# A change to a kernel

A Trainium2 kernel in Tile for eight cores. Each change is traced through the code before it is run; then its result is given, and at the end why.

## The inputs

From the reference program:

~~~python
D_MODEL = 1024
BATCH = 1
SEQ = 256
DEPTH = 2
DEC_BATCH = 1
DEC_SEQ = 2048
PAST_LEN = 512
GRID_W = 64
N_MIXERS = 2
N_CONV_LAYERS = (DEPTH + 1) // 2
N_NA_LAYERS = DEPTH // 2
CONV_WIDTH = D_MODEL
CONV_K = 31
N_HEADS = 16
HEAD_DIM = D_MODEL // N_HEADS
NA_WIDTH = N_HEADS * HEAD_DIM
NA_ROW_WIN = 8
NA_COL_WIN = 16
Q_BLOCK = 128
EPS = 1e-6
NEG_INF = -1e30
kernel_name = 'hybrid_conv_natten_prefix_dit_step'
_drawn_inputs = setup_float32
def setup_float32(seed: int = 0) -> dict:
    key = jax.random.key(0)
    ks = jax.random.split(key, 20)
    f32 = jnp.float32
    nrm = lambda k, shape, s: jax.random.normal(k, shape, f32) * s
    return {
        'x_prompt': nrm(ks[0], (BATCH, SEQ, D_MODEL), 1.0),
        'x_sample': nrm(ks[1], (DEC_BATCH, DEC_SEQ, D_MODEL), 1.0),
        'c': nrm(ks[2], (DEC_BATCH, D_MODEL), 1.0),
        'cache_k': nrm(ks[3], (DEC_BATCH, N_NA_LAYERS, PAST_LEN, N_HEADS, HEAD_DIM), 1.0),
        'cache_v': nrm(ks[4], (DEC_BATCH, N_NA_LAYERS, PAST_LEN, N_HEADS, HEAD_DIM), 1.0),
        'c_ctx': nrm(ks[5], (D_MODEL,), 1.0),
        'norm_g': 1.0 + nrm(ks[6], (DEPTH, D_MODEL), 0.02),
        'ada_w': nrm(ks[7], (DEPTH, D_MODEL, 3 * D_MODEL), 0.5 * D_MODEL ** -0.5),
        'ada_b': nrm(ks[8], (DEPTH, 3 * D_MODEL), 0.02),
        'conv_w_in': nrm(ks[9], (N_CONV_LAYERS, D_MODEL, 3 * CONV_WIDTH), D_MODEL ** -0.5),
        'conv_dw_w': nrm(ks[10], (N_CONV_LAYERS, CONV_K, CONV_WIDTH), CONV_K ** -0.5),
        'conv_dw_b': nrm(ks[11], (N_CONV_LAYERS, CONV_WIDTH), 0.02),
        'conv_ln_g': 1.0 + nrm(ks[12], (N_CONV_LAYERS, CONV_WIDTH), 0.02),
        'conv_ln_b': nrm(ks[13], (N_CONV_LAYERS, CONV_WIDTH), 0.02),
        'conv_w_out': nrm(ks[14], (N_CONV_LAYERS, CONV_WIDTH, D_MODEL), CONV_WIDTH ** -0.5),
        'na_w_in': nrm(ks[15], (N_NA_LAYERS, D_MODEL, 4 * NA_WIDTH), D_MODEL ** -0.5),
        'na_rpb': nrm(ks[16], (N_NA_LAYERS, N_HEADS, 2 * NA_ROW_WIN - 1, 2 * NA_COL_WIN - 1), 0.1),
        'na_w_out': nrm(ks[17], (N_NA_LAYERS, NA_WIDTH, D_MODEL), NA_WIDTH ** -0.5),
        'final_g': 1.0 + nrm(ks[18], (D_MODEL,), 0.02),
    }
def setup_float32(seed=0):
    import zlib
    import numpy as np
    out = dict(_drawn_inputs(seed))
    spreads = {}
    factors = {'cache_k': 5.229,
     'cache_v': 4.376,
     'norm_g': 2.965,
     'conv_dw_b': 8.0,
     'conv_ln_g': 8.0,
     'conv_ln_b': 8.0,
     'na_rpb': 64.0,
     'final_g': 8.202}
    for name, (base, spread) in spreads.items():
        noise = np.random.default_rng([zlib.crc32(name.encode()), seed]).standard_normal(out[name].shape)
        drawn = base * np.exp(spread * noise) if base else spread * noise
        out[name] = __import__('jax').numpy.asarray(drawn.astype(out[name].dtype))
    for name, factor in factors.items():
        out[name] = (out[name] * factor).astype(out[name].dtype)
    return out
def setup_inputs():
    return {k: jnp.asarray(v).astype(jnp.bfloat16) for k, v in setup_float32(0).items()}
~~~

## The kernel

This version passes the check below. Parts that the changes do not touch are left out, as marked.

~~~python
import ml_dtypes
import numpy as np
import concourse.bass as bass
from concourse import mybir
from concourse.libnrt import PhysicalAddress, logical_to_physical_core_id
from concourse.kernels.custom_comms.operand import get_peer_info
BF = mybir.dt.bfloat16
F32 = mybir.dt.float32
I32 = mybir.dt.int32
AF = mybir.ActivationFunctionType
OP = mybir.AluOpType
AX = mybir.AxisListType
CORES = ("core_a", "core_b", "hbm")
GROUPS = [list(range(8))]
EPS = 1e-6
XW = 352
CW = 320
TW = 288
ND = [12] * 7 + [6]
RT = [(0, 11), (4, 15), (12, 15), (20, 12)]
RTYPE = [0, 1, 1, 2]
TY_ROW = [(4, 11), (0, 15), (0, 12)]
COL0 = [0, 8, 24, 32]
TY_COL = [16, 8, 0]
CTYPE = [0, 1, 1, 2]
TYOFF = {}
# ... lines 27 to 31 left out
BTOT = _o
def input_shard_spec():
    return {
        "cache_k": (None, None, None, CORES, None),
        "cache_v": (None, None, None, CORES, None),
        "na_rpb": (None, CORES, None, None),
        "ada_w": (None, None, CORES),
        "ada_b": (None, CORES),
    }
def _mask_table():
# ... lines 42 to 44 left out
    for a in range(3):
        rt = reps_r[a]
        k0 = RT[rt][0]
        for b in range(3):
            nr = RT[rt][1]
            j = reps_c[b]
            nr = (nr + 3) // 4 * 4
            blk = np.full((8, 16, nr, 32), -1e30, np.float32)
            for qr in range(8):
                r = rt * 8 + qr
# ... lines 55 to 61 left out
            o = TYOFF[(a, b)]
            m[:, o:o + nr * 32] = blk.reshape(128, nr * 32)
    return m
def kernel(tc, ins, outs):
    nc = tc.nc
    V, S, T, G, SY = nc.vector, nc.scalar, nc.tensor, nc.gpsimd, nc.sync
    pid = nc.partition_id()
    ident_d = nc.inline_tensor(np.eye(128, dtype=ml_dtypes.bfloat16), name="c_ident")
    identf_d = nc.inline_tensor(np.eye(48, dtype=np.float32), name="c_identf")
    mask_d = nc.inline_tensor(_mask_table().astype(ml_dtypes.bfloat16), name="c_mask")
    edge = np.ones((8, 128, 2), np.float32)
    edge[0, :, 0] = 0
# ... lines 74 to 77 left out
    with st_all:
        P = st_all.enter_context(tc.tile_pool(name="persist", bufs=1))
        pss = ExitStack()
        PSX = [pss.enter_context(tc.tile_pool(name="ps", bufs=8, space=bass.MemoryType.PSUM, reuse_waits="tile"))]
        def ps(shape, dt=F32, name="ps"):
            return PSX[0].tile(shape, dt, name=name, tag="ps")
        x1T = P.tile([128, 8, TW], F32, name="x1T")
        AD = [P.tile([128, 2, 24], F32, name=f"AD{l}") for l in range(2)]
        GS = [P.tile([128, 2, 8], F32, name=f"GS{l}") for l in range(2)]
        vecs = P.tile([128, 48], F32, name="vecs")
        wnq = P.tile([128, 8, 4, 128], BF, name="wnq")
        h1 = [P.tile([128, 8, w], BF, name=f"h1{i}") for i, w in enumerate((128, 160))]
        OWN = [(0, 128), (128, 288)]
        ident = P.tile([128, 128], BF, name="ident")
        identf = P.tile([48, 48], F32, name="identf")
        ones = P.tile([128, 128], BF, name="ones")
        kcl = P.tile([128, 4, 128], BF, name="kcl")
        vc = P.tile([128, 4, 2, 65], BF, name="vc")
        edget = P.tile([128, 2], F32, name="edget")
        epst = P.tile([128, 1], F32, name="epst")
        warm2 = P.tile([128, 1], F32, name="warm2")
        l0s = ExitStack()
        L0 = l0s.enter_context(tc.tile_pool(name="l0", bufs=1))
        es = ExitStack()
        E = es.enter_context(tc.tile_pool(name="early", bufs=1))
        PE, DVE, ACT, SP = (mybir.EngineType.PE, mybir.EngineType.DVE, mybir.EngineType.Activation, mybir.EngineType.SP)
# ... lines 104 to 109 left out
        warm = E.tile([128, 1], F32, name="warm")
        cst = E.tile([16, 128], BF, name="cst")
        rowW = E.tile([124, 2, 128], BF, name="rowW")
        rowA = E.tile([48, 128], BF, name="rowA")
        adab = E.tile([2, 2, 384], BF, name="adab")
        xa = E.tile([128, 3, 1024], BF, name="xa")
        xn0 = E.tile([128, 3, 1024], BF, name="xn0")
        ssq = E.tile([128, 3], F32, name="ssq")
        csl = E.tile([16, 128], BF, name="csl")
        cT = E.tile([128, 2, 8], BF, name="cT")
        ag48 = [E.tile([48, 128], F32, name=f"ag48{l}") for l in range(2)]
        wdw = L0.tile([128, 248], F32, name="wdw")
        wdwb = L0.tile([128, 248], BF, name="wdwb")
        xT = L0.tile([128, 8, XW], BF, name="xT")
        xh = L0.tile([128, 8, XW], BF, name="xh")
        dg = [L0.tile([128, 31 - ND[m], 128], BF, name=f"dg{m}") for m in range(8)]
        adaw, agat = [], []
        def load_adaw(l):
            adaw.append(E.tile([128, 8, 384], BF, name="adaw", tag="adaw", bufs=1))
            SY.dma_start(out=adaw[l][:], in_=ins["ada_w"][l, :, :].rearrange("(k p) n -> p k n", p=128))
        def ada_rows(l):
            pa = ps([2, 384], name="pa")
            for k in range(8):
                T.matmul(pa[:], lhsT=cT[:, :, k], rhs=adaw[l][:, k, :], start=(k == 0), stop=(k == 7))
            return pa
        def ada_send(l, pa):
            arow = E.tile([2, 384], F32, name="arow", tag="arow", bufs=1)
            agat.append(E.tile([2, 8, 384], F32, name="agat", tag="agat", bufs=1))
            V.tensor_tensor(out=arow[:], in0=pa[:], in1=adab[:, l, :], op=OP.add)
            with tc.collective(replica_groups=GROUPS, shared_outs=[agat[l][:]], sems=1) as cc:
                inc = cc.remote_dma_broadcast_einops(agat[l][:], arow[:], remote_sem=cc.sems[0], repeat="R p f -> S p R f")
                cc.wait_inc(cc.sems[0], inc, acquire=[agat[l][:]])
        def ada_recv(l):
            for s in range(2):
                SY.dma_start(out=ag48[l][s * 24:(s + 1) * 24, :],
                             in_=agat[l][s:s + 1, :, :].rearrange("s r (m c) -> s (r m) c", c=128))
        def ada_params(l):
            pp = ps([128, 48], name="pp")
            T.matmul(pp[:], lhsT=ag48[l][:], rhs=identf[:], start=True, stop=True)
            V.tensor_copy(out=AD[l][:].rearrange("p a b -> p (a b)"), in_=pp[:])
            for s in range(2):
                V.scalar_tensor_tensor(out=GS[l][:, s, :], in0=AD[l][:, s, 8:16], scalar=1.0,
                                       in1=vecs[:, l * 8:(l + 1) * 8], op0=OP.add, op1=OP.mult)
        def diag_v(m, i0, i1):
            t0 = ND[m]
            wsl = wdwb[:, :].rearrange("p (t k) -> p t k", k=8)[:, t0 + i0:t0 + i1, m]
            V.tensor_tensor(out=dg[m][:, i0:i1, :], in0=ident[:].unsqueeze(1).to_broadcast([128, i1 - i0, 128]),
                            in1=wsl.unsqueeze(2).to_broadcast([128, i1 - i0, 128]), op=OP.mult)
        def diag_s(m, i0, i1):
            for i in range(i0, i1):
                t = ND[m] + i
                S.activation(out=dg[m][:, i, :], in_=ident[:], func=AF.Copy, scale=wdw[:, t * 8 + m:t * 8 + m + 1])
        def xpose(src, t):
            w = 128 if t < 2 else 96
            px = ps([128, 8, 128], BF, name="px")
            for k in range(8):
                T.transpose(px[:, k, 0:w], src[0:w, t, k * 128:(k + 1) * 128], ident[0:w, 0:w])
            return px
        with tc.manual_schedule(engines={PE, DVE, ACT, SP}):
            SY.dma_start(out=cst[0:8, :], in_=ins["c"].rearrange("o (k p) -> (o k) p", p=128))
            S.dma_start(out=cst[8:16, :], in_=ins["c_ctx"].rearrange("(k p) -> k p", p=128))
            S.dma_start(out=ident[:], in_=ident_d[:, :])
# ... lines 172 to 176 left out
            G.memset(xa[96:128, 2, :], 0.0)
            SY.dma_start(out=xa[:, 0:2, :], in_=xs[0, bass.ds(pid * 256, 256), :].rearrange("(t p) d -> p t d", p=128))
            SY.dma_start(out=xa[0:16, 2, :], in_=xs[0, bass.ds(pl * 256 + 240, 16), :])
            S.dma_start(out=xa[16:32, 2, :], in_=xs[0, bass.ds(pr * 256, 16), :])
            SY.dma_start(out=xa[32:48, 2, :], in_=xp[0, bass.ds(pl * 32 + 16, 16), :])
            S.dma_start(out=xa[48:80, 2, :], in_=xp[0, bass.ds(pid * 32, 32), :])
            SY.dma_start(out=xa[80:96, 2, :], in_=xp[0, bass.ds(pr * 32, 16), :])
            G.dma_start(out=rowA[0:16, :], in_=ins["norm_g"].rearrange("l (k p) -> (l k) p", p=128))
            for i, nm in enumerate(["conv_dw_b", "conv_ln_g", "conv_ln_b"]):
# ... lines 186 to 188 left out
            wa = L0.tile([128, 8, 1024], BF, name="wa", tag="w", bufs=3)
            wb = L0.tile([128, 8, 1024], BF, name="wb", tag="w", bufs=3)
            SY.dma_start(out=wb[:, :, 0:512], in_=wsrc[:, :, 1024:1536])
            V.memset(warm[:], 0.0)
            V.memset(ones[:], 1.0 / 1024)
# ... lines 194 to 209 left out
            ada_recv(0)
            SY.dma_start(out=wa[:, :, 0:512], in_=wsrc[:, :, 0:512])
            SY.dma_start(out=wb[:, :, 512:1024], in_=wsrc[:, :, 1536:2048])
            SY.dma_start(out=wa[:, :, 512:1024], in_=wsrc[:, :, 512:1024])
            load_adaw(1)
            wz = L0.tile([128, 8, 1024], BF, name="wz", tag="w", bufs=3)
            SY.dma_start(out=wz[:], in_=wsrc[:, :, 2048:3072])
            SY.dma_start(out=kcl[:], in_=ins["cache_k"][0, 0].rearrange("(a p) h d -> p a (h d)", p=128))
            G.memset(vc[:, :, :, 64:65], 1.0)
            for h in range(2):
                SY.dma_start(out=vc[:, :, h, 0:64], in_=ins["cache_v"][0, 0, :, h, :].rearrange("(a p) d -> p a d", p=128))
            V.tensor_tensor_reduce(out=xn0[:, 1, :], in0=xa[:, 1, :], in1=xa[:, 1, :], scale=1.0, scalar=0.0, op0=OP.mult, op1=OP.add,
                                   accum_out=ssq[:, 1:2])
            for t in (0, 2):
# ... lines 224 to 240 left out
            for k in range(8):
                for s, (a, b) in enumerate([(0, 288), (288, 352)]):
# ... lines 243 to 245 left out
                    else:
                        V.tensor_scalar(out=h0[:, k, a:b], in0=xh[:, k, a:b], scalar1=GS[0][:, s, k:k + 1],
                                        scalar2=AD[0][:, s, k:k + 1], op0=OP.mult, op1=OP.add)
            for a, e in [(0, 0), (272, 1), (288, 0), (336, 1)]:
                V.tensor_scalar_mul(h0[:, :, a:a + 16], h0[:, :, a:a + 16], edget[:, e:e + 1])
# ... lines 251 to 257 left out
        u = L0.tile([128, 8, XW], BF, name="u")
        v = L0.tile([128, 8, CW], BF, name="v")
        zs = L0.tile([128, 8, CW], BF, name="zs")
        vq = L0.tile([128, 8, CW], BF, name="vq")
        pcs, accs = {}, {}
        def ab(m):
            pa_ = ps([128, XW], name="pa_")
            pb_ = ps([128, XW], name="pb_")
            for k in range(8):
                T.matmul(pb_[:], lhsT=wb[:, k, m * 128:(m + 1) * 128], rhs=h0[:, k, :], start=(k == 0), stop=(k == 7))
            for k in range(8):
                T.matmul(pa_[:], lhsT=wa[:, k, m * 128:(m + 1) * 128], rhs=h0[:, k, :], start=(k == 0), stop=(k == 7))
            sg = L0.tile([128, XW], F32, name="sg", tag="sg", bufs=2)
            S.activation(out=sg[:], in_=pb_[:], func=AF.Tanh, scale=0.5)
            V.scalar_tensor_tensor(out=u[:, m, :], in0=sg[:], scalar=1.0, in1=pa_[:], op0=OP.add, op1=OP.mult)
        def conv(m):
            pc = ps([128, CW], name="pc")
            pcs[m] = pc
            for i, t in enumerate(range(ND[m], 31)):
                T.matmul(pc[:], lhsT=dg[m][:, i, :], rhs=u[:, m, 1 + t:1 + t + CW], start=(t == ND[m]), stop=(t == 30))
        def tap(m, t):
            if t == 0:
                accs[m] = L0.tile([128, CW], F32, name="acc", tag="acc", bufs=3)
                V.tensor_scalar(out=accs[m][:], in0=u[:, m, 1:1 + CW], scalar1=wdw[:, m:m + 1], scalar2=vecs[:, 16 + m:17 + m],
                                op0=OP.mult, op1=OP.add)
            else:
                V.scalar_tensor_tensor(out=accs[m][:], in0=u[:, m, 1 + t:1 + t + CW], scalar=wdw[:, t * 8 + m:t * 8 + m + 1],
                                       in1=accs[m][:], op0=OP.mult, op1=OP.add)
        def taps(m):
            for i in range(6):
                if m > 0:
                    tap(m - 1, 6 + i)
                if m < 8:
                    tap(m, i)
        def vfin(m):
            V.tensor_tensor(out=v[:, m, :], in0=pcs[m][:], in1=accs[m][:], op=OP.add)
        def vsq(m):
            S.activation(out=vq[:, m, :], in_=v[:, m, :], func=AF.Square)
        def diag_g(m, i0, i1):
            for i in range(i0, i1):
                t = ND[m] + i
                G.tensor_scalar_mul(dg[m][:, i, :], ident[:], wdw[:, t * 8 + m:t * 8 + m + 1])
        def stats(k):
            T.matmul(pmu[:], lhsT=ones[:], rhs=v[:, k, :], start=(k == 0), stop=(k == 7))
            T.matmul(pms[:], lhsT=ones[:], rhs=vq[:, k, :], start=(k == 0), stop=(k == 7))
        mu = L0.tile([128, CW], F32, name="mu")
        mu2 = rs1 = None
        r1t = L0.tile([128, TW], F32, name="r1t")
        sq1 = vq
        t2 = u
        HALF = [((0, 128), [(0, 0, 128, 0, 16)]),
                ((128, CW), [(0, 0, 128, 128, 144), (1, 160, 192, 256, 304)])]
        pzs, t1s, pos, xns = {}, {}, {}, {}
        def zmm(hf, m0, nm):
            a, b = HALF[hf][0]
            pz = ps([128, nm, b - a], name="pz")
            for i in range(nm):
                for k in range(8):
                    T.matmul(pz[:, i, :], lhsT=wz[:, k, (m0 + i) * 128:(m0 + i + 1) * 128], rhs=h0[:, k, 16 + a:16 + b],
                             start=(k == 0), stop=(k == 7))
            pzs[(hf, m0)] = (pz, nm)
        def zsil(hf, m0):
            a, b = HALF[hf][0]
            pz, nm = pzs.pop((hf, m0))
            S.activation(out=zs[:, m0:m0 + nm, a:b], in_=pz[:], func=AF.Silu)
        def ln_sub(hf, k0):
            a, b = HALF[hf][0]
            t1 = L0.tile([128, 4, b - a], F32, name="t1", tag=f"t1{hf}", bufs=2)
            t1s[(hf, k0)] = t1
            V.tensor_tensor(out=t1[:], in0=v[:, k0:k0 + 4, a:b], in1=mu[:, a:b].unsqueeze(1).to_broadcast([128, 4, b - a]), op=OP.subtract)
        def ln_mul(hf, k0):
            a, b = HALF[hf][0]
            t1 = t1s[(hf, k0)]
            V.tensor_tensor(out=t1[:], in0=t1[:], in1=rs1[:, a:b].unsqueeze(1).to_broadcast([128, 4, b - a]), op=OP.mult)
        def ln_silu(hf, k):
            a, b = HALF[hf][0]
            S.activation(out=t2[:, k, a:b], in_=t1s[(hf, k // 4 * 4)][:, k % 4, :], func=AF.Silu, scale=vecs[:, 24 + k:25 + k],
                         bias=vecs[:, 32 + k:33 + k])
        def zmul(hf, k0):
            a, b = HALF[hf][0]
            V.tensor_tensor(out=zs[:, k0:k0 + 4, a:b], in0=t2[:, k0:k0 + 4, a:b], in1=zs[:, k0:k0 + 4, a:b], op=OP.mult)
        def outproj(hf, m):
            (a, b), segs = HALF[hf]
            po = ps([128, b - a], name="po")
            for k in range(8):
                T.matmul(po[:], lhsT=wo[:, k, m * 128:(m + 1) * 128], rhs=zs[:, k, a:b], start=(k == 0), stop=(k == 7))
            for s, c0, c1, d, x0 in segs:
                V.scalar_tensor_tensor(out=x1T[:, m, d:d + c1 - c0], in0=po[:, c0:c1], scalar=AD[0][:, s, 16 + m:17 + m],
                                       in1=xT[:, m, x0:x0 + c1 - c0], op0=OP.mult, op1=OP.add)
        def sq(hf, m0, nm, eng):
            d0, d1 = OWN[hf]
            xv = x1T[:, m0:m0 + nm, d0:d1]
            if eng is S:
                S.activation(out=sq1[:, m0:m0 + nm, d0:d1], in_=xv, func=AF.Square)
            else:
                eng.tensor_tensor(out=sq1[:, m0:m0 + nm, d0:d1], in0=xv, in1=xv, op=OP.mult)
        def norm_r(hf):
            d0, d1 = OWN[hf]
            pq = ps([128, TW], name="pq")
            for k in range(8):
                T.matmul(pq[:, d0:d1], lhsT=ones[:], rhs=sq1[:, k, d0:d1], start=(k == 0), stop=(k == 7))
            S.activation(out=r1t[:, d0:d1], in_=pq[:, d0:d1], func=AF.Abs_reciprocal_sqrt, bias=epst[:, 0:1])
        def norm_x(hf, k0):
            d0, d1 = OWN[hf]
            xn = xns[(hf, k0)] = u[:, k0:k0 + 4, d0:d1]
            V.tensor_tensor(out=xn, in0=x1T[:, k0:k0 + 4, d0:d1],
                            in1=r1t[:, d0:d1].unsqueeze(1).to_broadcast([128, 4, d1 - d0]), op=OP.mult)
        def norm_h(hf, k):
            d0, d1 = OWN[hf]
            xn = xns[(hf, k // 4 * 4)]
            for s, (a, b) in enumerate([(d0, min(d1, 256)), (256, d1)]):
                if b <= a:
                    continue
                if k % 4 == 3 and s == 0:
                    S.activation(out=h1[hf][:, k, a - d0:b - d0], in_=xn[:, k % 4, a - d0:b - d0], func=AF.Identity,
                                 scale=GS[1][:, s, k:k + 1], bias=AD[1][:, s, k:k + 1])
                else:
                    V.tensor_scalar(out=h1[hf][:, k, a - d0:b - d0], in0=xn[:, k % 4, a - d0:b - d0], scalar1=GS[1][:, s, k:k + 1],
                                    scalar2=AD[1][:, s, k:k + 1], op0=OP.mult, op1=OP.add)
        def gather(i):
            with tc.collective(replica_groups=GROUPS, shared_outs=[H[i][:]], sems=1) as cc:
                inc = cc.remote_dma_broadcast_einops(H[i][:].rearrange("p r k t -> p r (k t)"), h1[i][:].rearrange("p k t -> p (k t)"),
                                                     remote_sem=cc.sems[0], repeat="R p f -> S p R f")
                cc.wait_inc(cc.sems[0], inc, acquire=[H[i][:]])
        with tc.manual_schedule(engines={PE, DVE, ACT}):
            pmu = ps([128, CW], name="pmu")
            pms = ps([128, CW], name="pms")
            for m in range(8):
# ... lines 386 to 405 left out
                if m == 3:
# ... lines 407 to 409 left out
                    R = hrs.enter_context(tc.tile_pool(name="hr", bufs=1, side="right", reuse_waits="tile"))
                    H = [R.tile([128, 8, 8, w], BF, name=f"H{i}") for i, w in enumerate((128, 160))]
                    tb = R.tile([16, 37, 48], BF, name="tb")
                    G.memset(tb[:], 0.0)
                    rsrc = ins["na_rpb"]
                    for q in range(16):
                        SY.dma_start(out=tb[q:q + 1, 4:34, q + 1:q + 32], in_=rsrc.rearrange("o h a c -> o (h a) c"))
                    base = R.tile([128, 2, 720], BF, name="base")
                    for r in range(8):
                        for h in range(2):
                            SY.dma_start(out=base[r * 16:(r + 1) * 16, h, :],
                                         in_=tb[:, 15 * h + 7 - r:15 * h + 22 - r, :].rearrange("q a b -> q (a b)"))
            wo = L0.tile([128, 8, 1024], BF, name="wo", tag="w", bufs=3)
            SY.dma_start(out=wo[:], in_=wosrc)
            nsrc = ins["na_w_in"][0].rearrange("(k p) (g n) -> p k g n", p=128, g=4)
            for g in range(4):
                SY.dma_start(out=wnq[:, :, g, :], in_=nsrc[:, :, g, bass.ds(pid * 128, 128)])
            vsq(6)
            conv(7)
# ... lines 429 to 437 left out
            mu2 = L0.tile([128, XW], F32, name="mu2", tag="sg", bufs=2)
            rs1 = L0.tile([128, XW], F32, name="rs1", tag="sg", bufs=2)
# ... lines 440 to 443 left out
            for a, b in ((0, 128), (128, CW)):
                V.scalar_tensor_tensor(out=mu2[:, a:b], in0=mu2[:, a:b], scalar=-1.0, in1=pms[:, a:b], op0=OP.mult, op1=OP.add)
                S.activation(out=rs1[:, a:b], in_=mu2[:, a:b], func=AF.Abs_reciprocal_sqrt, bias=epst[:, 0:1])
            S.activation(out=warm2[:], in_=rs1[:, 128:129], func=AF.Silu)
            ln_mul(0, 0)
            ln_sub(0, 4)
            ln_mul(0, 4)
            for k0 in (0, 4):
                zsil(0, k0)
                for k in range(k0, k0 + 4):
                    ln_silu(0, k)
            ln_sub(1, 0)
            ln_mul(1, 0)
            zmul(0, 0)
            ln_sub(1, 4)
            zmul(0, 4)
            ln_mul(1, 4)
            for m in range(4):
                outproj(0, m)
            for k in range(8):
                ln_silu(1, k)
            S.activation(out=warm2[:], in_=t2[:, 7, 128:129], func=AF.Abs_reciprocal_sqrt, scale=0.0, bias=epst[:, 0:1])
            sq(0, 0, 4, V)
            for m in range(4, 8):
                outproj(0, m)
            sq(0, 4, 2, S)
            sq(0, 6, 2, V)
            norm_r(0)
            zmm(1, 6, 2)
            S.activation(out=warm2[:], in_=r1t[:, 0:1], func=AF.Silu)
            norm_x(0, 0)
            norm_x(0, 4)
            for k in range(8):
                norm_h(0, k)
            gather(0)
            for m0 in range(0, 8, 2):
                zsil(1, m0)
                if m0 % 4 == 2:
                    zmul(1, m0 - 2)
            for m in range(8):
                outproj(1, m)
                if m % 2:
                    sq(1, m - 1, 2, S)
                if m == 5:
                    S.activation(out=warm2[:], in_=sq1[:, 5, 128:129], func=AF.Abs_reciprocal_sqrt, scale=0.0, bias=epst[:, 0:1])
            norm_r(1)
            norm_x(1, 0)
            for k in range(4):
                norm_h(1, k)
            norm_x(1, 4)
            for k in range(4, 8):
                norm_h(1, k)
            S.activation(out=warm2[:], in_=r1t[:, 128:129], func=AF.Silu)
            gather(1)
        l0s.close()
        pss.close()
        PS = pss.enter_context(tc.tile_pool(name="psa", bufs=2, space=bass.MemoryType.PSUM, reuse_waits="tile"))
        M = st_all.enter_context(tc.tile_pool(name="mid", bufs=1, reuse_waits="tile"))
        PW = (128, 96, 64)
        JP = [(0, 0), (0, 64), (1, 0), (2, 0)]
        GT = [M.tile([128, 8, w], BF, name=f"GT{i}") for i, w in enumerate(PW)]
        GR = [M.tile([128, 8, w], BF, name=f"GR{i}") for i, w in enumerate(PW)]
        x1k = [M.tile([128, 1024], BF, name=f"x1k{i}") for i in range(3)]
        GBS = M.tile([128, 1024], BF, name="GBS")
        GBP = M.tile([96, 1024], BF, name="GBP")
        FG = M.tile([128, 1024], BF, name="FG")
        X1C = [(0, 0), (1, 0), (1, 96)]
        def x1c(p, a, b):
            i, o = X1C[p]
            return h1[i][:, :, o + a:o + b]
        for j in range(4):
            p, o = JP[j]
            for w in range(4):
                G.tensor_copy(out=x1c(p, o + w * 16, o + w * 16 + 16), in_=x1T[:, :, w * 64 + j * 16:w * 64 + j * 16 + 16])
        G.tensor_copy(out=x1c(1, 64, 96), in_=x1T[:, :, 256:288])
        l1s = ExitStack()
        r2s = ExitStack()
        R2 = r2s.enter_context(tc.tile_pool(name="r2", bufs=1, side="right", reuse_waits="tile"))
        L1 = l1s.enter_context(tc.tile_pool(name="l1", bufs=1, reuse_waits="tile"))
        wno = M.tile([128, 8, 1024], BF, name="wno")
        biasT = M.tile([128, 2, BTOT], BF, name="biasT")
        for h in range(2):
            SY.dma_start(out=biasT[:, h, :], in_=mask_d[:, :])
        def bias_sum(h, a):
            r0, nr = TY_ROW[a]
            for b in range(3):
                o = TYOFF[(a, b)]
                dst = biasT[:, h, o:o + nr * 32].rearrange("p (r c) -> p r c", c=32)
                srcv = base[:, h, :].rearrange("p (r c) -> p r c", c=48)[:, r0:r0 + nr, TY_COL[b]:TY_COL[b] + 32]
                V.tensor_tensor(out=dst, in0=dst, in1=srcv, op=OP.add)
        nosrc = ins["na_w_out"][0].rearrange("(k p) n -> p k n", p=128)
        for k in range(0, 8, 4):
            SY.dma_start(out=wno[:, k:k + 4, :], in_=nosrc[:, k:k + 4, :])
        Kca = [L1.tile([128, 512], BF, name=f"Kca{h}") for h in range(2)]
        for h in range(2):
            G.memset(Kca[h][64:128, :], 0.0)
            G.memset(Kca[h][64:65, :], 1.0)
        Qa = [L1.tile([128, 4, 4, 128], BF, name=f"Qa{h}") for h in range(2)]
        MM = [L1.tile([128, 128], BF, name=f"MM{i}") for i in range(4)]
        for t_ in MM:
            G.memset(t_[:], 0.0)
        KT = L1.tile([128, 2048], BF, name="KT")
        Kb = [L1.tile([128, 4, 32, 32], BF, name=f"Kb{h}") for h in range(2)]
        ZT = L1.tile([128, 2048], BF, name="ZT")
        ZP = L1.tile([128, 256], BF, name="ZP")
        QP = [L1.tile([128, 256], BF, name=f"QP{h}") for h in range(2)]
        for h in range(2):
            G.memset(QP[h][64 - h * 64:128 - h * 64, :], 0.0)
        KP = L1.tile([128, 256], BF, name="KP")
        VP = L1.tile([128, 2, 2, 65], BF, name="VP")
        kv = L1.tile([128, 2, 2, 128], BF, name="kv")
        Vn = R2.tile([128, 16, 2, 65], BF, name="Vn")
        Vb = L1.tile([128, 4, 8, 2, 65], BF, name="Vb")
        G.memset(Vn[:, :, :, 64:65], 1.0)
        G.memset(VP[:, :, :, 64:65], 1.0)
        for h in range(2):
            G.memset(Qa[h][64:128, :, :, :], 0.0)
            G.memset(Kb[h][64:128, :, :, :], 0.0)
            G.memset(Kb[h][64:65, :, :, :], 1.0)
        HP = R2.tile([128, 8, 8, 32], BF, name="HP")
        HPf = HP[:].rearrange("p k r t -> p k (r t)")
        def halfview(t, a):
            return t.rearrange("p (r a c) -> p r a c", a=2, c=128)[:, :, a, :]
        def proj(g, rhs, n):
            p = PS.tile([128, 512], F32, name="pqk", tag="s", bufs=3)
            for k in range(8):
                T.matmul(p[:, 0:n], lhsT=wnq[:, k, g, :], rhs=rhs(k), start=(k == 0), stop=(k == 7))
            return p
        def kproj(a, i):
            p = proj(1, lambda k: H[a][:, 4 * i:4 * i + 4, k, 0:128], 512)
            S.copy(halfview(KT[:, :], a)[:, 4 * i:4 * i + 4, :], p[:].rearrange("p (r c) -> p r c", c=128))
            for h in range(2):
                for j in range(4):
                    src = KT[h * 64:(h + 1) * 64, :].rearrange("p (r a w c) -> p r a w c", a=2, w=2, c=64)
                    dst = Kb[h][0:64, j, :, :].rearrange("p (r a w) c -> p r a w c", a=2, w=2)
                    V.tensor_copy(out=dst[:, 4 * i:4 * i + 4, a, :, :], in_=src[:, 4 * i:4 * i + 4, a, :, COL0[j]:COL0[j] + 32])
        def qproj(a, i):
            p = proj(0, lambda k: H[a][:, 4 * i:4 * i + 4, k, 0:128], 512)
            for r in range(4):
                rr = 4 * i + r
                pin = p[:, r * 128:(r + 1) * 128].rearrange("p (w j c) -> p j w c", w=2, j=4)
                q0 = (rr % 2) * 64 + a * 32
                for h in range(2):
                    dst = Qa[h][0:64, :, rr // 2, q0:q0 + 32].rearrange("p j (w c) -> p j w c", w=2)
                    if i:
                        S.mul(dst, pin[h * 64:(h + 1) * 64], 0.125)
                    else:
                        V.tensor_scalar_mul(dst, pin[h * 64:(h + 1) * 64], 0.125)
        def zproj1(a, i):
            p = proj(3, lambda k: H[a][:, 4 * i:4 * i + 4, k, 0:128], 512)
            S.activation(out=halfview(ZT[:, :], a)[:, 4 * i:4 * i + 4, :], in_=p[:].rearrange("p (r c) -> p r c", c=128), func=AF.Silu)
        def vproj(a, r):
            tag = ("o", "d", "f", "d")[r % 4]
            p = PS.tile([128, 512], F32, name="pvv", tag=tag, bufs=2 if tag == "d" else 1)[:, 0:128]
            for k in range(8):
                T.matmul(p[:], lhsT=H[a][:, r, k, 0:128], rhs=wnq[:, k, 2, :], start=(k == 0), stop=(k == 7))
            S.copy(Vn[:, 2 * r + a, :, 0:64], p[:].rearrange("p (h d) -> p h d", h=2))
        def vblocks(a):
            for j in range(4):
                for w in range(2):
                    src = Vn[w * 64 + COL0[j]:w * 64 + COL0[j] + 32, a::2, :, :]
                    SY.dma_start(out=Vb[(2 * a + w) * 32:(2 * a + w + 1) * 32, j, :, :, :], in_=src)
        A = l1s.enter_context(tc.tile_pool(name="attn", bufs=2, reuse_waits="tile"))
        st = {}
        def geo(i):
            u, h = i // 2, i % 2
            j, rt = u // 4, u % 4
            k0, nr = RT[rt]
            return u, h, j, rt, k0, nr, TYOFF[(RTYPE[rt], CTYPE[j])], (nr + 3) // 4
        def a_score(i, which):
            u, h, j, rt, k0, nr, o, nch = geo(i)
            t = PS.tile([128, 512], F32, name="s" + which, tag="s", bufs=3)
            if which == "c":
                T.matmul(t[:], lhsT=Qa[h][:, j, rt, :], rhs=Kca[h][:], start=True, stop=True)
            else:
                T.matmul(t[:, 0:nr * 32], lhsT=Qa[h][:, j, rt, :], rhs=Kb[h][:, j, k0:k0 + nr, :].rearrange("p r c -> p (r c)"),
                         start=True, stop=True)
            st[("s" + which, i)] = t
        def a_max1(i):
            m2 = A.tile([128, 1], F32, name="m2", bufs=4)
            V.tensor_reduce(out=m2[:], in_=st.pop(("sc", i))[:], axis=AX.X, op=OP.max, negate=True)
            st[("m2", i)] = m2
        def a_max2(i):
            u, h, j, rt, k0, nr, o, nch = geo(i)
            W = nr * 32
            mm = MM[i % 4]
            tt = A.tile([128, 480], BF, name="tt", bufs=2)
            V.tensor_tensor_reduce(out=tt[:, 0:W], in0=st.pop(("sl", i))[:, 0:W], in1=biasT[:, h, o:o + W], scale=-1.0,
                                   scalar=st.pop(("m2", i))[:], op0=OP.add, op1=OP.min, accum_out=mm[:, 0:1])
            st[("mm", i)] = mm
        def qrow(i):
            u, h, j, rt, k0, nr, o, nch = geo(i)
            return Qa[h][:, j, rt, :]
        def a_mrow(i):
            pn = PS.tile([128, 128], F32, name="pn", tag="m", bufs=1)
            T.matmul(pn[:], lhsT=st.pop(("mm", i))[:], rhs=ident[:], start=True, stop=True)
            S.copy(qrow(i)[64:65, :], pn[0:1, :])
        def a_exp(i, between):
            u, h, j, rt, k0, nr, o, nch = geo(i)
            lc = PS.tile([128, 4, 128], F32, name="lc", tag="d", bufs=2)
            for c_ in range(nch):
                T.matmul(lc[:, c_, :], lhsT=biasT[:, h, o + c_ * 128:o + c_ * 128 + 128], rhs=ident[:], start=True, stop=False)
                T.matmul(lc[:, c_, :], lhsT=Kb[h][:, j, k0 + 4 * c_:k0 + 4 * c_ + 4, :].rearrange("p r c -> p (r c)"), rhs=qrow(i),
                         start=False, stop=True)
            pl_ = A.tile([128, 4, 128], BF, name="pl_", bufs=3)
# ... lines 649 to 651 left out
            cc_ = PS.tile([128, 4, 128], F32, name="cc", tag="d", bufs=2)
            for c_ in range(4):
                T.matmul(cc_[:, c_, :], lhsT=Kca[h][:, c_ * 128:(c_ + 1) * 128], rhs=qrow(i), start=True, stop=True)
            pcx = A.tile([128, 4, 128], BF, name="pcx", bufs=3)
            S.activation(out=pcx[:], in_=cc_[:], func=AF.Exp)
            st[("p", i)] = (pl_, pcx)
        def a_av(i):
            u, h, j, rt, k0, nr, o, nch = geo(i)
            if h == 0:
                st[("po", u)] = PS.tile([128, 2, 65], F32, name="po2", tag="o", bufs=1)
            po2 = st[("po", u)]
            pl_, pcx = st.pop(("p", i))
            for c_ in range(nch):
                T.matmul(po2[:, h, :], lhsT=pl_[:, c_, :], rhs=Vb[:, j, k0 // 4 + c_, h, :], start=(c_ == 0), stop=False)
            for c_ in range(4):
                T.matmul(po2[:, h, :], lhsT=pcx[:, c_, :], rhs=vc[:, c_, h, :], start=False, stop=(c_ == 3))
        def a_norm1(po2):
            rc = A.tile([128, 2], F32, name="rc", bufs=4)
            V.reciprocal(out=rc[:], in_=po2[:, :, 64])
            return rc
        def a_norm2(po2, rc):
            at = A.tile([128, 128], BF, name="at", bufs=3)
            V.tensor_tensor(out=at[:].rearrange("p (h d) -> p h d", h=2), in0=po2[:, :, 0:64],
                            in1=rc[:].unsqueeze(2).to_broadcast([128, 2, 64]), op=OP.mult)
            return at
        def a_pt(u):
            pt = PS.tile([128, 128], BF, name="pt", tag="m", bufs=1)
            T.transpose(pt[:], st.pop(("at", u))[:], ident[:])
            st[("pt", u)] = pt
        def a_gate(u, half):
            j, rt = u // 4, u % 4
            pt = st[("pt", u)]
            r = 2 * rt + half
            z = ZT[:, r * 256:(r + 1) * 256].rearrange("p (r c) -> p r c", c=64)[:, :, j * 16:(j + 1) * 16]
            pp, o = JP[j]
            V.tensor_tensor(out=GT[pp][:, r, o:o + 64].rearrange("p (r c) -> p r c", c=16),
                            in0=pt[:, half * 64:(half + 1) * 64].rearrange("p (r c) -> p r c", c=16), in1=z, op=OP.mult)
        def p_scores(t):
            d = st.setdefault(("pr", t), {})
            sp = PS.tile([128, 2, 256], F32, name="sp", tag="s", bufs=3)
            for h in range(2):
                T.matmul(sp[:, h, :], lhsT=QP[h][:, t * 128:(t + 1) * 128], rhs=KP[:], start=True, stop=True)
            d["s"] = sp
        def p_softmax(t):
            d = st[("pr", t)]
            d["p"] = []
            mx = A.tile([128, 2], F32, name="mx", bufs=4)
            V.tensor_reduce(out=mx[:], in_=d["s"][:], axis=AX.X, op=OP.max, negate=True)
            for h in range(2):
                pp_ = A.tile([128, 256], BF, name="pp_", bufs=4)
                S.activation(out=pp_[:], in_=d["s"][:, h, :], func=AF.Exp, bias=mx[:, h:h + 1])
                d["p"].append(pp_)
        def p_tr(t):
            d = st[("pr", t)]
            ptp = PS.tile([128, 4, 128], BF, name="ptp", tag="d", bufs=2)
            for h in range(2):
                for c_ in range(2):
                    T.transpose(ptp[:, 2 * h + c_, :], d["p"][h][:, c_ * 128:(c_ + 1) * 128], ident[:])
            d["t"] = A.tile([128, 4, 128], BF, name="pts", bufs=1)
            S.copy(d["t"][:], ptp[:])
        def p_av(t):
            d = st[("pr", t)]
            po2 = PS.tile([128, 2, 65], F32, name="pp2", tag="f", bufs=1)
            for h in range(2):
                for c_ in range(2):
                    T.matmul(po2[:, h, :], lhsT=d["t"][:, 2 * h + c_, :], rhs=VP[:, c_, h, :], start=(c_ == 0), stop=(c_ == 1))
            d["at"] = a_norm2(po2, a_norm1(po2))
        def p_out(t):
            d = st.pop(("pr", t))
            pt = PS.tile([128, 128], BF, name="pt", tag="m", bufs=1)
            T.transpose(pt[:], d["at"][:], ident[:])
            V.tensor_tensor(out=GT[1][:, 4 * t:4 * t + 4, 64:96], in0=pt[:].rearrange("p (r c) -> p r c", r=4),
                            in1=ZP[:, t * 128:(t + 1) * 128].rearrange("p (r c) -> p r c", r=4), op=OP.mult)
        def a2a(i):
            with tc.collective(replica_groups=GROUPS, shared_outs=[GR[i][:]], sems=1) as cc:
                inc = cc.remote_dma_broadcast_einops(GR[i][:], GT[i][:], remote_sem=cc.sems[0], rearrange="R p S f -> S p R f")
                cc.wait_inc(cc.sems[0], inc, acquire=[GR[i][:]])
        def cache_send():
            with tc.collective(replica_groups=GROUPS, shared_outs=[kvg[:]], sems=1) as cc:
                inc = cc.remote_dma_broadcast_einops(kvg[:], kv[:].rearrange("p t g c -> p (t g c)"),
                                                     remote_sem=cc.sems[0], repeat="R p f -> S p R f")
                cc.wait_inc(cc.sems[0], inc, acquire=[kvg[:]])
            for t in range(2):
                for g in range(2):
                    SY.dma_start(out=outs[2 + g][0, 0, t * 128:(t + 1) * 128].rearrange("p (r h) d -> p r (h d)", h=2),
                                 in_=kvg[:, :, t * 256 + g * 128:t * 256 + (g + 1) * 128])
        bcs = []
        for i in range(3):
            bc = R2.tile([128, 8, 128], BF, name="bc", tag="bc", bufs=1)
            bcs.append(bc)
            if i == 2:
                G.tensor_copy(out=bc[:], in_=vecs[:, 40:48].unsqueeze(2).to_broadcast([128, 8, 128]))
            else:
                n0 = (128, 64)[i]
                G.tensor_copy(out=bc[:, :, 0:n0], in_=AD[1][:, 0, 16:24].unsqueeze(2).to_broadcast([128, 8, n0]))
                if i == 1:
                    G.tensor_copy(out=bc[:, :, 64:96], in_=AD[1][:, 1, 16:24].unsqueeze(2).to_broadcast([128, 8, 32]))
        def row_vec(i):
            dst, w = ((GBS, 128), (GBP, 96), (FG, 128))[i]
            for hh in range(2):
                p = PS.tile([128, 512], F32, name="prv", tag=("o", "f")[hh], bufs=1)
                for m in range(4):
                    T.matmul(p[0:w, m * 128:(m + 1) * 128], lhsT=bcs[i][:, hh * 4 + m, 0:w], rhs=ident[:], start=True, stop=True)
                S.copy(dst[:, hh * 512:(hh + 1) * 512], p[0:w, :])
        def x1_rows(i):
            p = PS.tile([128, 8, 128], BF, name="px1", tag="d", bufs=2)
            w = PW[i]
            for m in range(8):
                T.transpose(p[0:w, m, :], x1c(i, 0, w)[:, m, :], ident[:])
            for hh in range(2):
                c = slice(hh * 512, (hh + 1) * 512)
                V.tensor_copy(out=x1k[i][0:w, c], in_=p[0:w, hh * 4:hh * 4 + 4, :].rearrange("p m c -> p (m c)")) if not hh else \
                    S.copy(x1k[i][0:w, c], p[0:w, hh * 4:hh * 4 + 4, :].rearrange("p m c -> p (m c)"))
        def kvproj(t, g):
            p = PS.tile([128, 512], F32, name="pvv", tag=("o", "f")[g], bufs=1)[:, 0:128]
            for k in range(8):
                T.matmul(p[:], lhsT=HPf[:, k, t * 128:(t + 1) * 128], rhs=wnq[:, k, 1 + g, :], start=(k == 0), stop=(k == 7))
            V.tensor_copy(out=kv[:, t, g, :], in_=p[:])
            if g == 1:
                V.tensor_copy(out=VP[:, t, :, 0:64], in_=kv[:, t, 1, :].rearrange("p (h d) -> p h d", h=2))
        kvg = L1.tile([128, 8, 512], BF, name="kvg")
        with tc.manual_schedule(engines={PE, DVE, ACT}):
            pk = PS.tile([128, 512], BF, name="pk", tag="d", bufs=2)
            for a in range(4):
                T.transpose(pk[:, a * 128:(a + 1) * 128], kcl[:, a, :], ident[:])
            for h in range(2):
                V.tensor_copy(out=Kca[h][0:64, :], in_=pk[h * 64:(h + 1) * 64, :])
            for i in range(2):
                kproj(0, i)
                bias_sum(i, 0)
            for r in range(8):
                vproj(0, r)
            vblocks(0)
            for i in range(2):
                qproj(0, i)
                bias_sum(i, 1)
            for i in range(2):
                zproj1(0, i)
                bias_sum(i, 2)
            for r in range(8):
                V.tensor_copy(out=HP[:, :, r, :], in_=H[1][:, r, :, 128:160])
            for i in range(2):
                kproj(1, i)
            p = proj(3, lambda k: HPf[:, k, :], 256)
            S.activation(out=ZP[:], in_=p[:, 0:256], func=AF.Silu)
            for i in range(2):
                zproj1(1, i)
            S.activation(out=warm2[:], in_=epst[:], func=AF.Exp)
            p = proj(1, lambda k: HPf[:, k, :], 256)
            S.copy(KP[:], p[:, 0:256])
            p = proj(0, lambda k: HPf[:, k, :], 256)
            for h in range(2):
                S.mul(QP[h][h * 64:(h + 1) * 64, :], p[h * 64:(h + 1) * 64, 0:256], 0.125)
            for i in range(2):
                qproj(1, i)
            for r in range(4):
                vproj(1, r)
            p_scores(0)
            p_scores(1)
            p_softmax(0)
            p_softmax(1)
            for r in range(4, 8):
                vproj(1, r)
            vblocks(1)
            for w in "cl":
                a_score(0, w)
            a_max1(0)
            a_max2(0)
            row_vec(0)
            a_score(1, "c")
            a_max1(1)
            row_vec(1)
            a_score(1, "l")
            a_max2(1)
            for g in range(2):
                kvproj(0, g)
            a_mrow(0)
            row_vec(2)
            for g in range(2):
                kvproj(1, g)
            cache_send()
        r2s.close()
        hrs.close()
        F = st_all.enter_context(tc.tile_pool(name="fin", bufs=1, side="right", reuse_waits="tile"))
        GB = (GBS, GBP, GBS)
        ov = outs[1][0].rearrange("(r w j c) d -> j w c r d", r=8, w=4, j=4)
        fin = {}
        YGS = [F.tile([PW[i], 8, 1024], BF, name=f"YG{i}") for i in range(3)]
        for t_ in YGS[1:]:
            G.memset(t_[:], 0.0)
        def f_begin(p):
            fin[p] = dict(y1=F.tile([128, 1024], F32, name="y1", tag="y1", bufs=2), y2=F.tile([128, 1024], F32, name="y2", tag="y2", bufs=1), ss=F.tile([128, 3], F32, name="ss", tag="ss", bufs=2),
                          y=F.tile([128, 1024], BF, name="Y", tag="Y", bufs=2))
        def f_mm(p, hh, k0, k1, tag):
            w = PW[p]
            if k0 == 0:
                fin[p][hh] = PS.tile([128, 512], F32, name="pf", tag=tag, bufs=3 if tag == "s" else 1)
            for k in range(k0, k1):
                T.matmul(fin[p][hh][0:w, :], lhsT=GR[p][:, k, :], rhs=wno[:, k, hh * 512:(hh + 1) * 512], start=(k == 0), stop=(k == 7))
        def f_evac(p, hh, late=True):
            w, d = PW[p], fin[p]
            c = slice(hh * 512, (hh + 1) * 512)
            V.tensor_tensor(out=d["y1"][0:w, c], in0=d[hh][0:w, :], in1=GB[p][0:w, c], op=OP.mult)
            (V if p else G).tensor_tensor(out=d["y1"][0:w, c], in0=d["y1"][0:w, c], in1=x1k[p][0:w, c], op=OP.add)
            if late:
                f_sq(p, hh)
        def f_sq(p, hh):
            w, d = PW[p], fin[p]
            c = slice(hh * 512, (hh + 1) * 512)
            S.activation(out=d["y"][0:w, c], in_=d["y1"][0:w, c], func=AF.Square, accum_out=d["ss"][0:w, hh:hh + 1])
            (V if p else G).tensor_tensor(out=d["y2"][0:w, c], in0=d["y1"][0:w, c], in1=FG[0:w, c], op=OP.mult)
        def f_norm(p):
            w, d = PW[p], fin[p]
            ss = d["ss"]
            (V if p else G).tensor_tensor(out=ss[0:w, 2:3], in0=ss[0:w, 0:1], in1=ss[0:w, 1:2], op=OP.add)
            if p > 0:
                S.activation(out=ss[0:w, 2:3], in_=ss[0:w, 2:3], func=AF.Abs_reciprocal_sqrt, scale=1.0 / 1024, bias=epst[0:w, 0:1])
                return
            x, y, t = d["n"] = [F.tile([128, 1], F32, name=f"nr{i}") for i in range(3)]
            G.tensor_scalar(out=x[0:w], in0=ss[0:w, 2:3], scalar1=1.0 / 1024, scalar2=EPS, op0=OP.mult, op1=OP.add)
        def f_newton(p):
            w, d = PW[p], fin[p]
            ss = d["ss"]
            x, y, t = d["n"]
            V.tensor_scalar(out=t[0:w].bitcast(I32), in0=x[0:w].bitcast(I32), scalar1=1, scalar2=None, op0=OP.arith_shift_right)
            G.tensor_scalar(out=y[0:w].bitcast(I32), in0=t[0:w].bitcast(I32), scalar1=-1, scalar2=0x5f3759df, op0=OP.mult, op1=OP.add)
            for it in range(3):
                G.tensor_tensor(out=t[0:w], in0=y[0:w], in1=y[0:w], op=OP.mult)
                G.tensor_tensor(out=t[0:w], in0=t[0:w], in1=x[0:w], op=OP.mult)
                G.tensor_scalar(out=t[0:w], in0=t[0:w], scalar1=-0.5, scalar2=1.5, op0=OP.mult, op1=OP.add)
                G.tensor_tensor(out=y[0:w] if it < 2 else ss[0:w, 2:3], in0=t[0:w], in1=y[0:w], op=OP.mult)
        def f_out(p):
            w, d = PW[p], fin[p]
            for hh in range(2):
                c = slice(hh * 512, (hh + 1) * 512)
                if hh:
                    S.activation(out=d["y"][0:w, c], in_=d["y2"][0:w, c], func=AF.Copy, scale=d["ss"][0:w, 2:3])
                else:
                    V.tensor_scalar_mul(d["y"][0:w, c], d["y2"][0:w, c], d["ss"][0:w, 2:3])
        def f_bcast(p):
            YG, w = YGS[p], PW[p]
            with tc.collective(replica_groups=GROUPS, shared_outs=[YG[0:w, :, :]], sems=1) as cc:
                i1 = cc.remote_dma_broadcast_einops(YG[0:w, :, :], fin[p]["y"][0:w, :], remote_sem=cc.sems[0], repeat="R p f -> S p R f")
                cc.wait_inc(cc.sems[0], i1, acquire=[YG[0:w, :, :]])
# ... lines 896 to 908 left out
        def f_store(p):
            YG = YGS[p]
            for j in range(4):
                if JP[j][0] == p:
                    for ww in range(4):
                        o = JP[j][1] + ww * 16
                        SY.dma_start(out=ov[j, ww], in_=YG[o:o + 16, :, :])
            if p == 1:
                SY.dma_start(out=outs[0][0].rearrange("(r p) d -> p r d", p=32), in_=YG[64:96, :, :])
        with tc.manual_schedule(engines={PE, DVE, ACT}):
            a_score(2, "c")
            a_score(2, "l")
            NI = 32
            for i in range(NI + 4):
# ... lines 923 to 927 left out
                if i < NI:
                    a_exp(i, (lambda: a_pt(u - 2)) if i % 2 == 0 and 0 <= u - 2 < 16 else None)
                elif i % 2 == 0 and 0 <= u - 2 < 16:
                    a_pt(u - 2)
                if i + 2 < NI:
                    a_max1(i + 2)
                if i % 2 == 1 and 0 <= u - 1 < 16:
                    st[("at", u - 1)] = a_norm2(st[("po", u - 1)], a_norm1(st.pop(("po", u - 1))))
                if i + 2 < NI:
                    a_max2(i + 2)
                if i % 2 == 0 and 0 <= u - 2 < 16:
                    a_gate(u - 2, 0)
                    a_gate(u - 2, 1)
# ... lines 941 to 998 left out
~~~

## The check

Each version is built for the chip and then run in the instruction-level simulator with its race detector on. The run must end, and the outputs must be finite and agree with the reference within bounds. A version can fail by a data race, a semaphore race, a deadlock, NaN or inf, wrong values, a read of memory that it has not written, or a refusal by the build. The simulator fills memory that was never written with NaN and refuses most reads of bytes that still belong to an earlier tile. Tile gives a tile its slot at its first write; tiles of one tag take their slots in the order in which the code first writes them, while other ready work may be reordered; a deadlock over slots is found when the kernel is built.

## Change 1, to the kernel above

~~~diff
--- before.py
+++ after.py
@@ -522,18 +522,16 @@
         L1 = l1s.enter_context(tc.tile_pool(name="l1", bufs=1, reuse_waits="tile"))
         wno = M.tile([128, 8, 1024], BF, name="wno")
         biasT = M.tile([128, 2, BTOT], BF, name="biasT")
-        for h in range(2):
-            SY.dma_start(out=biasT[:, h, :], in_=mask_d[:, :])
+        SY.dma_start(out=biasT[:, 0, :], in_=mask_d[:, :])
         def bias_sum(h, a):
             r0, nr = TY_ROW[a]
             for b in range(3):
                 o = TYOFF[(a, b)]
                 dst = biasT[:, h, o:o + nr * 32].rearrange("p (r c) -> p r c", c=32)
                 srcv = base[:, h, :].rearrange("p (r c) -> p r c", c=48)[:, r0:r0 + nr, TY_COL[b]:TY_COL[b] + 32]
-                V.tensor_tensor(out=dst, in0=dst, in1=srcv, op=OP.add)
+                src0 = biasT[:, 0, o:o + nr * 32].rearrange("p (r c) -> p r c", c=32)
+                V.tensor_tensor(out=dst, in0=src0, in1=srcv, op=OP.add)
         nosrc = ins["na_w_out"][0].rearrange("(k p) n -> p k n", p=128)
-        for k in range(0, 8, 4):
-            SY.dma_start(out=wno[:, k:k + 4, :], in_=nosrc[:, k:k + 4, :])
         Kca = [L1.tile([128, 512], BF, name=f"Kca{h}") for h in range(2)]
         for h in range(2):
             G.memset(Kca[h][64:128, :], 0.0)
@@ -778,16 +776,18 @@
                 V.tensor_copy(out=Kca[h][0:64, :], in_=pk[h * 64:(h + 1) * 64, :])
             for i in range(2):
                 kproj(0, i)
-                bias_sum(i, 0)
+                bias_sum(1 - i, 0)
             for r in range(8):
                 vproj(0, r)
             vblocks(0)
+            for k in range(0, 8, 4):
+                SY.dma_start(out=wno[:, k:k + 4, :], in_=nosrc[:, k:k + 4, :])
             for i in range(2):
                 qproj(0, i)
-                bias_sum(i, 1)
+                bias_sum(1 - i, 1)
             for i in range(2):
                 zproj1(0, i)
-                bias_sum(i, 2)
+                bias_sum(1 - i, 2)
             for r in range(8):
                 V.tensor_copy(out=HP[:, :, r, :], in_=H[1][:, r, :, 128:160])
             for i in range(2):
~~~

### Trace

1. The hunks, in order.
   - The mask load shrinks from two DMAs (`h` = 0, 1) to one that fills `biasT[:, 0, :]`; `biasT` is [128, 2, BTOT] bf16 in pool `mid`, bufs=1.
   - `bias_sum` reads `src0` from slice 0 for both heads, and still writes `dst` in slice `h`.
   - The two `wno` DMAs (k = 0, 4) leave the set-up code.
   - `bias_sum(i, 0)` becomes `bias_sum(1 - i, 0)`.
   - The `wno` DMAs reappear after `vblocks(0)`.
   - `bias_sum(i, 1)` and `bias_sum(i, 2)` become `1 - i`.
   No semaphore, PSUM bank or pool tag is altered.

2. Does the in-place sum spoil the mask that the other head needs? For `a` = 0 the trips are i=0, h=1: slice 1 = slice 0 + `base[:, 1]`. Then i=1, h=0: slice 0 = slice 0 + `base[:, 0]`, in place. The same order holds for `a` = 1 and 2. Each (a, b) block is therefore read raw for h=1 before it is overwritten for h=0. All are `V.tensor_tensor` on one engine, DVE is under `manual_schedule` in code order, and Tile tracks the write-after-read on slice 0. The original order, h=0 first, would have added both heads' tables; the `1 - i` prevents that. Closed.

3. Are the operands legal? `dst`, `src0` and `srcv` are SBUF, bf16, on partitions 0-127, shape [128, nr, 32]. Both inputs start at partition 0, so the quadrant condition that the Trainium skill sets for two SBUF inputs of a Vector instruction is met. Values for h=1 are the same mask plus the same `base[:, 1]` as before. Closed.

4. Does moving `wno` break a read? `nosrc` is defined before the manual block. The DMA is on SP, which is not in `engines={PE, DVE, ACT}`, so it is issued like the neighbouring `vblocks` DMAs. `wno` is first read in `f_mm`, defined and used after this block. It is its own tag in `mid`, bufs=1, and the same two trips, k = 0 and 4, cover all 8 k slices. Tile makes the matmuls wait for the load. `bias_sum` does not touch `wno`. Closed.

5. Who now writes slice 1 of `biasT`? Before, `SY.dma_start(out=biasT[:, h, :], in_=mask_d[:, :])` wrote all BTOT columns of it. Now the only writer is `dst = biasT[:, h, o:o + nr * 32]` with `r0, nr = TY_ROW[a]`. With `TY_ROW = [(4, 11), (0, 15), (0, 12)]` the widths are:
   - a=0: 11 * 32 = 352 columns from `o`;
   - a=1: 15 * 32 = 480 columns;
   - a=2: 12 * 32 = 384 columns.

6. How wide is a block in the table? `_mask_table` does `nr = (nr + 3) // 4 * 4`, then `m[:, o:o + nr * 32] = blk.reshape(128, nr * 32)`. With RT heights 11, 15 and 12 the padded heights are 12, 16 and 12, so the blocks are 384, 512 and 384 columns wide. The block begins as `np.full(..., -1e30)`. So columns o+352..o+383 of each a=0 block and o+480..o+511 of each a=1 block hold mask padding that arrived only through the DMA.
   Could another block's `dst` cover those columns? The assignment of `TYOFF` is left out. Were the stride only the unpadded 352, the 384-wide assignment for each block would spill over its neighbour and the next one would replace the padding; row 11 would then not be masked off for the passing kernel. The table's width of nr * 32 with padded nr is what the printed lines give for a block. On that layout, no `dst` reaches the padding.

7. Is the padding of slice 1 read? `a_max2` reads `biasT[:, h, o:o + W]` with W = nr * 32 from `RT`: 352, 480 or 384. It stops short of the padding. `a_exp` is different: `nch = (nr + 3) // 4`, and for each `c_` the matmul takes `lhsT=biasT[:, h, o + c_ * 128:o + c_ * 128 + 128]`. First trip with h=1 is i=1: u=0, j=0, rt=0, k0=0, nr=11, nch=3. For c_=0 the columns are o..o+127 and for c_=1 o+128..o+255, both written. For c_=2 they are o+256..o+383, of which o+352..o+383 were never written in slice 1: 32 columns by 128 partitions.
   A middle trip, i=3: rt=1, nr=15, nch=4, c_=3 reads o+384..o+511, with o+480..o+511 unwritten. For rt=3 (i=7), nr=12, nch=3 reads exactly 384 columns, all written. The last trip, i=31, is rt=3 too and clean. For h=0 the DMA still covers everything.

8. What lies in those bytes? `mid` opens after `l0s.close()`, so its space can fall where `l0` tiles stood, or on bytes never used. The rows of the stationary operand become the outputs' partitions: the unwritten columns are the last 32 output rows of `lc[:, 2, :]`. Those rows go on towards `pl_` and, through `lhsT=pl_[:, c_, :]`, into the sum of `po2` over all 128 keys of the chunk. So the contents are not masked away anywhere printed: the padding's -1e30 was itself the mask. Only the activation inside `a_exp` is left out, and the read by the matmul comes before it.

9. Can Tile's dependency tracking close this? Tracking orders the read after writes that exist; here no write exists for these columns, so there is nothing to wait for. The read happens on every schedule, at a_exp(1).

10. Weighing. The order of the head sums, operand legality and the moved `wno` load all close. The remaining fault is certain: slice 1's padding columns lost their only writer, and the first h=1 `a_exp` reads them in its third chunk. The bytes are either an earlier tile's, which the simulator refuses, or NaN fill. Either way it is a read of unwritten memory, met before any NaN can reach an output. The forecast is a failure by that read; NaN on the way is the second possibility.

Verdict before the run: it reads memory that it has not written, or goes out of bounds (chance of passing: 4 in 100).

### Result

The version read memory that it had not written, or went out of bounds.

~~~text
concourse.bass_interp.WorkerFailure: Worker process crashed during simulation: 1 (exit code 1), 2 (exit code 1), 3 (exit code 1), 4 (exit code 1), 5 (exit code 1), 6 (exit code 1), 7 (exit code 1), 8 (exit code 1)
Worker 1 raised RuntimeError: Attempt to read data for sbuf tensor biasT_1470 (id: 102) accessed memory that's potentially conflicting with
- dg6_152 (line 125, id: 45)
(The other workers' errors are in this exception's `raised`, and on stderr.)
~~~

## Trying a fix

Step 7 found it. `biasT_1470` (id: 102) is the tensor whose slice 1 `a_exp(1)` reads at o+352..o+383; `dg6_152` (line 125, id: 45) is the `l0` tile of step 8 still owning those bytes. The repair must supply slice 1's padding in every a=0 and a=1 block.

~~~diff
--- before.py
+++ after.py
@@ -532,4 +532,7 @@
                 src0 = biasT[:, 0, o:o + nr * 32].rearrange("p (r c) -> p r c", c=32)
                 V.tensor_tensor(out=dst, in0=src0, in1=srcv, op=OP.add)
+                if h == 1 and nr % 4:
+                    e0, e1 = o + nr * 32, o + (nr + 3) // 4 * 128
+                    V.tensor_copy(out=biasT[:, 1, e0:e1], in_=biasT[:, 0, e0:e1])
         nosrc = ins["na_w_out"][0].rearrange("(k p) n -> p k n", p=128)
         Kca = [L1.tile([128, 512], BF, name=f"Kca{h}") for h in range(2)]
~~~

Six copies of 32 columns give slice 1 the mask's own padding: 352 to 384 and 480 to 512; a=2 needs none. The sums never write slice 0's padding, so it is still raw. The copies add no tile and sit on DVE before any `a_exp`. The risks are a left-out `TYOFF` stride that differs from the padded width, and a second fault hidden behind this read, such as one from the moved `wno` load. Both look small. Chance of passing: 93 in 100.

The patched version passed the check.

The run confirms that slice 1's padding lacked a writer, and the patch cures it: the six copies supply real mask values. It does not show which read came first, because the message names no instruction, so `a_exp(1)` rests on the trace. The patched version was not run on a chip. The patch gives up no part of the change and adds six Vector instructions. Mask DMAs of only those columns in the set-up code would also serve.

## Why change 1 failed

The rule that decides the case stands in "The check": the simulator refuses most reads of bytes that still belong to an earlier tile, this one among them. Writes to other bytes of the new tile do not end that: `biasT` had been written elsewhere, and the read was still refused.

In the kernel before the change, the second mask DMA wrote every column of slice 1 and so protected these reads.

The results on a chip would likely be wrong (not run): `_mask_table` starts each block at `-1e30`, so without that padding the keys of a padding row get stale bytes as bias.

The trace in hindsight. Step 7 decided it, with step 5's count of the columns that the sums write.

Step 8 is false where it says "The rows of the stationary operand become the outputs' partitions": with `lhsT` its columns do, as that step's own next clause needs. Its "Only the activation inside `a_exp` is left out" is also unsupported: three lines are left out there, and the printed lines of `a_exp` never use `between`.

Step 6's block stride was inferred, since the `TYOFF` lines are left out. Steps 8 and 10 left open whether the bytes were an old tile's or NaN fill; the message settles that the refused read touched an old tile's. The patched version shows that the head order and the later `wno` load pass the check.

To carry over. When a full-tile load is replaced by computed writes, compare the width each later reader takes, rounded up to its chunks, with the width the new writer covers; here padding columns had only the removed DMA as writer.
